# A change to a kernel

A Trainium2 kernel in Tile for eight cores. Each change is traced through the code before it is run; then its result is given, and at the end why.

## The inputs

From the reference program:

~~~python
D_MODEL = 2048
BATCH = 1
SEQ = 256
DEPTH = 1
HEAD_DIM = 128
SB_HEADS = 8
NSA_HEADS = 8
NSA_KV_GROUPS = 2
NSA_HPG = NSA_HEADS // NSA_KV_GROUPS
CMP_BLOCK = 32
CMP_STRIDE = 16
SLC_BLOCK = 64
N_SELECT = 16
WINDOW = 512
Q_BLOCK = 128
SLC_Q_BLOCK = 64
D_FF = 5632
NORM_EPS = 1e-6
NEG_INF = -1e30
FORCED_SCORE = 1e9
IN_SIZES = ([SB_HEADS * HEAD_DIM] * 3 + [NSA_HEADS * HEAD_DIM]
            + [NSA_KV_GROUPS * HEAD_DIM] * 6 + [3 * NSA_HEADS, 2 * D_MODEL])
IN_COLS = sum(IN_SIZES)
kernel_name = "hybrid_stickbreaking_nsa_macaron_block"
_drawn_inputs = setup_float32
def setup_float32(seed: int = 0) -> dict:
    key = jax.random.key(0)
    ks = jax.random.split(key, 22)
    f32 = jnp.float32
    L = DEPTH
    dense = lambda k, shape, fan_in: jax.random.normal(k, shape, f32) * fan_in ** -0.5
    gain = lambda k: 1.0 + 0.02 * jax.random.normal(k, (L, D_MODEL), f32)
    return {
        "x": jax.random.normal(ks[0], (BATCH, SEQ, D_MODEL), f32),
        "ffn1_pre_g": gain(ks[1]),
        "ffn1_w_in": dense(ks[2], (L, D_MODEL, 2 * D_FF), D_MODEL),
        "ffn1_w_out": dense(ks[3], (L, D_FF, D_MODEL), D_FF),
        "ffn1_post_g": gain(ks[4]),
        "mix_pre_g": gain(ks[5]),
        "w_in": dense(ks[6], (L, D_MODEL, IN_COLS), D_MODEL),
        "cmp_pos_k": 0.02 * jax.random.normal(ks[7], (L, CMP_BLOCK, HEAD_DIM), f32),
        "cmp_k_w1": dense(ks[8], (L, CMP_BLOCK * HEAD_DIM, HEAD_DIM), CMP_BLOCK * HEAD_DIM),
        "cmp_k_w2": dense(ks[9], (L, HEAD_DIM, HEAD_DIM), HEAD_DIM),
        "cmp_pos_v": 0.02 * jax.random.normal(ks[10], (L, CMP_BLOCK, HEAD_DIM), f32),
        "cmp_v_w1": dense(ks[11], (L, CMP_BLOCK * HEAD_DIM, HEAD_DIM), CMP_BLOCK * HEAD_DIM),
        "cmp_v_w2": dense(ks[12], (L, HEAD_DIM, HEAD_DIM), HEAD_DIM),
        "w_branch_sb": dense(ks[13], (L, SB_HEADS * HEAD_DIM, D_MODEL), SB_HEADS * HEAD_DIM),
        "w_branch_nsa": dense(ks[14], (L, NSA_HEADS * HEAD_DIM, D_MODEL), NSA_HEADS * HEAD_DIM),
        "w_out": dense(ks[15], (L, D_MODEL, D_MODEL), D_MODEL),
        "mix_post_g": gain(ks[16]),
        "ffn2_pre_g": gain(ks[17]),
        "ffn2_w_in": dense(ks[18], (L, D_MODEL, 2 * D_FF), D_MODEL),
        "ffn2_w_out": dense(ks[19], (L, D_FF, D_MODEL), D_FF),
        "ffn2_post_g": gain(ks[20]),
    }
def setup_float32(seed=0):
    import zlib
    import numpy as np
    out = dict(_drawn_inputs(seed))
    spreads = {}
    factors = {'ffn1_pre_g': 3.527,
     'ffn1_post_g': 5.35,
     'mix_pre_g': 3.046,
     'cmp_pos_k': 28.971,
     'cmp_pos_v': 27.742,
     'mix_post_g': 12.349,
     'ffn2_pre_g': 19.716,
     'ffn2_post_g': 36.948}
    for name, (base, spread) in spreads.items():
        noise = np.random.default_rng([zlib.crc32(name.encode()), seed]).standard_normal(out[name].shape)
        drawn = base * np.exp(spread * noise) if base else spread * noise
        out[name] = __import__('jax').numpy.asarray(drawn.astype(out[name].dtype))
    for name, factor in factors.items():
        out[name] = (out[name] * factor).astype(out[name].dtype)
    return out
def setup_inputs():
    return {k: jnp.asarray(v).astype(jnp.bfloat16) for k, v in setup_float32(0).items()}
~~~

## The kernel

This version passes the check below. Parts that the changes do not touch are left out, as marked.

~~~python
import numpy as np
import ml_dtypes
import concourse.bass as bass
import concourse.tile as tile
from concourse import mybir
bf = mybir.dt.bfloat16
f32 = mybir.dt.float32
A = mybir.AluOpType
AF = mybir.ActivationFunctionType
AX = mybir.AxisListType.X
ET = mybir.EngineType
NB = ml_dtypes.bfloat16
ALL = ("core_a", "core_b", "hbm")
SCALE = 128.0 ** -0.5
NEG = -1e30
EPS = 1e-6
def input_shard_spec():
    c2 = (None, None, ALL)
    c1 = (None, ALL)
    r1 = (None, ALL, None)
    return {
        "ffn2_w_out": c2, "w_branch_sb": c2, "w_branch_nsa": c2, "w_out": c2,
        "ffn1_post_g": c1, "mix_pre_g": c1, "mix_post_g": c1, "ffn2_pre_g": c1, "ffn2_post_g": c1,
        "ffn1_w_out": r1, "cmp_k_w1": r1, "cmp_v_w1": r1, "cmp_pos_k": r1, "cmp_pos_v": r1,
    }
def _common_table():
    i = np.arange(128)
    ident = np.eye(128)
    negtri = -(i[:, None] > i[None, :]).astype(np.float64)
    negones = -np.ones((128, 128))
    past = (i[:, None] < i[None, :]).astype(np.float64)
    negm = np.where(past > 0, 0.0, NEG)
    return np.concatenate([ident, negtri, negones, past, negm], axis=1).astype(NB)
def _sel_table():
    t = np.zeros((128, 4))
    for r in range(8):
        for i, w in enumerate((1.0, 1.0, 2.0, 1.0)):
            t[4 * r + i, i] = w / 2048
    return t.astype(NB)
def _head_table():
# ... lines 41 to 53 left out
    return out.astype(NB)
def kernel(tc, ins, outs):
    nc = tc.nc
    with tc.sbuf_pool(name="sb", bufs=1) as sb, tc.psum_pool(name="ps", bufs=1) as pp:
        with tc.manual_schedule(engines={ET.PE, ET.SP, ET.Activation, ET.DVE, ET.Pool}):
            _body(tc, nc, sb, pp, ins, outs)
def _body(tc, nc, sb, pp, ins, outs):
    x_in = ins["x"][0]
    out = outs[0][0]
    V, S, P = nc.vector, nc.scalar, nc.tensor
# ... lines 64 to 67 left out
    def st(shape, dt=f32, name="t", tag="", bufs=None):
        names[name] = names.get(name, 0) + 1
        return sb.tile(shape, dt, name=f"{name}_{names[name]}", tag=tag, bufs=bufs)
    def ps(tag="mm", dt=f32):
        names["ps"] = names.get("ps", 0) + 1
        n = {"mm": 4, "y": 2, "st": 2}[tag]
        return pp.tile([128, 512 if dt == f32 else 1024], dt, name=f"ps_{names['ps']}", tag="p" + tag, bufs=n)
    begun = set()
    def mm(o, l, r, start, stop):
        first = o.tensor.name not in begun
        begun.add(o.tensor.name)
        P.matmul(o, l, r, start=first, stop=stop, skip_group_check=True)
    class Stream:
        def __init__(self, items):
            self.items = items
        def fill(self, n=None):
            n = len(self.items) if n is None else n
            for it in self.items[:n]:
                it()
            self.items = self.items[n:]
# ... lines 88 to 98 left out
    pw = ps("st")
    for i in range(5):
        mm(pw[:], warm[:, 0:128], warm[:], True, True)
    nc.scalar.dma_start(out=cst[:, 128:640], in_=common[:, 128:640])
    gst2 = st([16, 128], bf, "gst2")
    row = 0
    for nm in ("ffn1_post_g", "mix_pre_g", "mix_post_g", "ffn2_pre_g"):
        nc.scalar.dma_start(out=gst2[row:row + 2, :], in_=ins[nm][0].rearrange("(k p) -> k p", p=128))
        row += 2
    for nm in ("cmp_pos_k", "cmp_pos_v"):
        nc.scalar.dma_start(out=gst2[row:row + 4, :], in_=ins[nm][0])
        row += 4
    pid = nc.sync.partition_id()
    vpid = nc.vector.partition_id()
    ident, negtri, negones = cst[:, 0:128], cst[:, 128:256], cst[:, 256:384]
    past, negm = cst[:, 384:512], cst[:, 512:640]
    eps = st([128, 1], f32, "eps")
    V.memset(eps[:], EPS)
    one = st([128, 1], f32, "one")
    V.memset(one[:], 1.0)
    sel = st([128, 4, 128], f32, "sel")
    selrow = st([128, 4], bf, "selrow")
    nc.scalar.dma_start(out=selrow[:], in_=nc.inline_tensor(_sel_table(), "sel_tab")[:, :])
    ones1f = st([128, 128], f32, "ones1f")
    V.memset(ones1f[:], 1.0)
    h1 = st([128, 16, 256], bf, "h1", tag="h8")
    queue = []
    issued = []
    WINDOW = 4
    def load(dst, src):
        d = nc.sync.dma_start(out=dst, in_=src)
        if len(issued) >= WINDOW:
            tc.add_manual_dep(d.ins, issued[-WINDOW].ins.name,
                              mybir.DependencyInfo(mybir.DependencyClass.Sync, mybir.DependencyReason.DATA),
                              reason="pace")
        issued.append(d)
        return d
    def load_wi(w_in):
        wa = st([128, 16, 2, 256], bf, "wia", tag="wia")
        v = w_in[0].rearrange("(k p) (t c) -> p k t c", p=128, t=2)
        for k in range(0, 16, 4):
            for t in range(2):
                load(wa[:, k:k + 4, t, :], v[:, k:k + 4, t, bass.ds(pid * 704, 256)])
        return wa
    def load_wb(w_in):
        wb = st([128, 16, 960], bf, "wib", tag="wib")
        v = w_in[0].rearrange("(k p) (t c) -> p k t c", p=128, t=2)
        for k in range(0, 16, 2):
            for t in range(2):
                load(wb[:, k:k + 2, t * 512:t * 512 + 448], v[:, k:k + 2, t, bass.ds(pid * 704 + 256, 448)])
        return wb
    def load_wo(w_out):
        wo = st([128, 44, 256], bf, "wo", tag="wo")
        v = w_out[0].rearrange("(r q) c -> q r c", q=704)
        for m in range(5):
            for r in range(0, 8, 4):
                load(wo[:, m * 8 + r:m * 8 + r + 4, :], v[m * 128:(m + 1) * 128, r:r + 4, :])
        v2 = w_out[0].rearrange("(j o q) c -> q j o c", q=704, o=2)
        for o in range(2):
            load(wo[o * 64:(o + 1) * 64, 40:44, :], v2[640:704, :, o, :])
        return wo
    xo = st([128, 2, 256], bf, "xo", tag="kT")
    wa1 = load_wi(ins["ffn1_w_in"])
    nc.sync.dma_start(out=xo[:], in_=x_in.rearrange("(h p) c -> p h c", p=128)[:, :, bass.ds(pid * 256, 256)])
    htab = st([128, 336], bf, "htab")
    nc.sync.dma_start(out=htab[:], in_=heads[bass.ds(pid, 1), :, :].rearrange("o p c -> p (o c)"))
    wb1 = load_wb(ins["ffn1_w_in"])
# ... lines 166 to 174 left out
    mw = ins["w_in"][0].rearrange("(k p) c -> p k c", p=128)
# ... lines 176 to 188 left out
    for i, nm in enumerate(("k", "v")):
        load(cw1[:, i], ins[f"cmp_{nm}_w1"][0].rearrange("(i d) h -> d i h", d=128))
        load(cw2[:, i], ins[f"cmp_{nm}_w2"][0])
    gpost = st([128, 256], bf, "gpost")
    nc.sync.dma_start(out=gpost[:], in_=ins["ffn2_post_g"][0].partition_broadcast(128))
    act = st([128, 48, 256], bf, "act", tag="act")
    xh1 = st([128, 2, 8, 2, 128], bf, "xh1")
    stats = [st([128, 128], f32, f"stats{i}") for i in range(4)]
    cpart = st([128, 8, 60], f32, "cpart")
    fstat = [st([128, 8, 1], f32, f"fstat{i}") for i in range(2)]
    gv = st([128, 40], f32, "gv")
    p0 = ps("st", bf)
    P.transpose(p0[:, 0:16], gst[:], ident[0:16, 0:16])
    V.tensor_copy(gv[:, 0:16], p0[:, 0:16])
    g1, gp1, gn1, gp2, gn2 = gv[:, 0:16], gv[:, 16:18], gv[:, 18:20], gv[:, 20:22], gv[:, 22:24]
    sq4 = st([128, 2, 2], f32, "sq4")
    junk = st([128, 1024], bf, "junk", tag="junk")
    for c in range(2):
        for h in range(2):
            pt = ps("mm", bf)
            for i in range(8):
                f = c * 8 + i
                P.transpose(pt[:, i * 128:(i + 1) * 128], xt[:, h, f * 128:(f + 1) * 128], ident)
            V.tensor_tensor(h1[:, c * 8:(c + 1) * 8, h * 128:(h + 1) * 128], pt[:].rearrange("p (a b) -> p a b", a=8),
                            g1[:, c * 8:(c + 1) * 8].unsqueeze(2).to_broadcast([128, 8, 128]), op=A.mult)
            S.activation(junk[:], xt[:, h, c * 1024:(c + 1) * 1024], AF.Square, accum_out=sq4[:, c, h:h + 1])
    ssum = st([128, 2], f32, "ssum")
    V.tensor_tensor(ssum[:], sq4[:, 0], sq4[:, 1], op=A.add)
    rst = st([128, 2], f32, "rst")
    S.activation(rst[:], ssum[:], AF.Ln, bias=eps[:], scale=1.0 / 2048)
    S.activation(rst[:], rst[:], AF.Exp, scale=-0.5)
    diag = st([128, 2, 128], f32, "diag", tag="xg", bufs=2)
    for h in range(2):
        V.tensor_scalar(diag[:, h], ident, rst[:, h:h + 1], None, op0=A.mult)
    R1 = st([128, 256], f32, "R1", tag="xgp", bufs=2)
    for t in stats:
        V.memset(t[:], 0.0)
    with tc.collective(replica_groups=[list(range(8))],
                       shared_outs=[act[:], xh1[:], cpart[:], *[s[:] for s in stats], *[f[:] for f in fstat]],
                       sems=60) as cc:
        nsem = [0]
        def send(dst, src, pat="R p f -> S p R f"):
            sem = cc.sems[nsem[0]]
            nsem[0] += 1
            inc = cc.remote_dma_broadcast_einops(dst, src, remote_sem=sem, repeat=pat)
            cc.wait_inc(sem, inc, acquire=[dst])
        def scatter(dst, src):
            sem = cc.sems[nsem[0]]
            nsem[0] += 1
            inc = cc.remote_dma_broadcast_einops(dst, src, remote_sem=sem, rearrange="R p S f -> S p R f")
            cc.wait_inc(sem, inc, acquire=[dst])
        def silu_mul(pg, pu, R, o, shape):
            t1 = st(shape, f32, "t1", tag="t1", bufs=2)
            V.tensor_tensor(t1[:], pg, R, op=A.mult)
            tcl = st(shape, f32, "tcl", tag="tcl", bufs=2)
            V.tensor_scalar(tcl[:], t1[:], -40.0, None, op0=A.max)
            S.activation(tcl[:], tcl[:], AF.Exp, scale=-1.0)
            S.activation(tcl[:], tcl[:], AF.Ln, bias=one[:shape[0]])
            S.activation(tcl[:], tcl[:], AF.Exp, scale=-1.0)
            t2 = st(shape, f32, "t2", tag="t2", bufs=2)
            V.tensor_tensor(t2[:], pu, R, op=A.mult)
            V.tensor_tensor(t1[:], t1[:], t2[:], op=A.mult)
            last = lambda: V.tensor_tensor(o, t1[:], tcl[:], op=A.mult)
            return last
        def unit_w(wa, wb, m, k):
            if m < 2:
                return [wa[:, k, t, m * 128:(m + 1) * 128] for t in range(2)]
            if m < 5:
                return [wb[:, k, t * 512 + (m - 2) * 128:t * 512 + (m - 1) * 128] for t in range(2)]
            return [wb[:, k, 384:512]]
        def join_rest(wb, k=0, n=16):
            V.tensor_copy(wb[:, k:k + n, 448:512], wb[:, k:k + n, 896:960])
        def unit_mm(pu, wa, wb, m, rhs, T, ks):
            for k in ks:
                for t, w in enumerate(unit_w(wa, wb, m, k)):
                    mm(pu[:, t * T:(t + 1) * T], w, rhs(k), k == 0, k == 15)
        def silu_own(pu, m):
            if m < 5:
                silu_mul(pu[:, 0:256], pu[:, 256:512], R1[:], act[:, 40 + m], [128, 256])()
            else:
                silu_mul(pu[0:64, 0:256], pu[64:128, 0:256], R1[0:64], act[0:64, 45], [64, 256])()
        pending = []
        def flush():
            while pending:
                pending.pop(0)()
        def unit_out(pu, m, R, T, off):
            if m < 5:
                a = st([128, T], bf, "au", tag="au", bufs=3)
                last = silu_mul(pu[:, 0:T], pu[:, T:2 * T], R, a[:], [128, T])
                dst = act[:, m * 8:(m + 1) * 8, off:off + T]
            else:
                a = st([64, T], bf, "ar", tag="ar", bufs=2)
                last = silu_mul(pu[0:64, 0:T], pu[64:128, 0:T], R[0:64], a[:], [64, T])
                dst = act[0:64, 40:48, off:off + T]
            flush()
            def done():
                last()
                send(dst, a[:])
            pending.append(done)
        def stack_rem(off, T):
            v = act[:, 40:48, off:off + T].rearrange("p (j o) t -> p o j t", o=2)
            V.tensor_copy(v[64:128, 0], v[0:64, 1])
        def wrow(kk):
            return kk if kk < 40 else 40 + (kk - 40) // 2
        def unit_ks(m):
            return range(m * 8, m * 8 + 8) if m < 5 else range(40, 48, 2)
        V.memset(act[64:128, 45], 0.0)
        rhs1 = lambda k: h1[:, k, :]
        pu = [ps("y"), ps("y")]
        for k0 in range(0, 16, 4):
            for m in range(2):
                unit_mm(pu[m], wa1, wb1, m, rhs1, 256, range(k0, k0 + 4))
            if k0 == 8:
                pR = ps("st")
                for h in range(2):
                    mm(pR[:, h * 128:(h + 1) * 128], ones1f[:], diag[:, h], True, True)
                S.copy(R1[:], pR[:, 0:256])
        for m in range(2):
            silu_own(pu[m], m)
        pu = {m: ps("mm") for m in (5, 2, 3, 4)}
        for k0 in range(0, 8, 2):
            for m in (2, 3, 4):
                unit_mm(pu[m], wa1, wb1, m, rhs1, 256, (k0, k0 + 1))
        join_rest(wb1)
        for m in (2, 5, 3, 4):
            unit_mm(pu[m], wa1, wb1, m, rhs1, 256, range(0 if m == 5 else 8, 16))
            silu_own(pu[m], m)
        wm = st([128, 16, 2, 256], bf, "wm", tag="wia")
        for b in range(2):
            for k in range(0, 16, 4):
                load(wm[:, k:k + 4, b, :], mw[:, k:k + 4, bass.ds(pid * 256 + 5656 + b * 2048, 256)])
        wbr = st([128, 2, 8, 256], bf, "wbr", tag="x8")
        for b, nm in enumerate(("w_branch_sb", "w_branch_nsa")):
            for k in range(0, 8, 4):
                load(wbr[:, b, k:k + 4], ins[nm][0].rearrange("(k p) c -> p k c", p=128)[:, k:k + 4])
        wov = st([128, 16, 256], bf, "wov", tag="h8")
        for k in range(0, 16, 4):
            load(wov[:, k:k + 4], ins["w_out"][0].rearrange("(k p) c -> p k c", p=128)[:, k:k + 4])
        p0 = ps("st", bf)
        P.transpose(p0[:, 0:16], gst2[:], ident[0:16, 0:16])
        V.tensor_copy(gv[:, 16:32], p0[:, 0:16])
        V.tensor_scalar(gv[:, 16:18], gv[:, 16:18], 0.5, None, op0=A.mult)
        V.tensor_copy(sel[:], selrow[:].unsqueeze(2).to_broadcast([128, 4, 128]))
        po = ps("st", bf)
        for h in range(2):
            for c in range(2):
                P.transpose(po[:, (c * 2 + h) * 128:(c * 2 + h + 1) * 128], xo[:, h, c * 128:(c + 1) * 128], ident)
        xown = st([128, 2, 256], f32, "xown", tag="xres", bufs=2)
        V.tensor_copy(xown[:].rearrange("p a b -> p (a b)"), po[:, 0:512])
        def bc2(ap):
            return ap.unsqueeze(1).to_broadcast([128, 2, 128])
# ... lines 340 to 344 left out
        class Bd:
            def __init__(self, h, sidx, gp, gn, xprev, xdst, xh):
# ... lines 347 to 350 left out
                self.xg = st([128, 2, 128], f32, "xg", tag="xg", bufs=2)
                self.xgp = st([128, 2, 128], f32, "xgp", tag="xgp", bufs=2)
                self.xsq = st([128, 2, 128], bf, "xsq", tag="xsq", bufs=2)
                if h == 0:
                    V.tensor_tensor(wcol[:, 0:2, 1:2], gp.unsqueeze(2), gp.unsqueeze(2), op=A.mult)
                for c in range(2):
                    V.tensor_scalar(self.xg[:, c], self.xprev[:, c], gn[:, c:c + 1], None, op0=A.mult)
                    V.tensor_scalar(self.xgp[:, c], self.xprev[:, c], gp[:, c:c + 1], None, op0=A.mult)
                S.activation(self.xsq[:], self.xprev, AF.Square)
            def squares(self, y):
                self.y = y = y[:, 0:256].rearrange("p (c t) -> p c t", c=2)
                self.sq = st([128, 2, 128], bf, "sq", tag="sq", bufs=2)
                S.activation(self.sq[:], y, AF.Square)
                self.xy = st([128, 2, 128], bf, "xy", tag="xy", bufs=2)
                V.tensor_tensor(self.xy[:], y, self.xgp[:], op=A.mult)
            def rows(self):
                p = ps("st")
                for c in range(2):
                    mm(p[:, 0:128], wcol[:, 3], self.xsq[:, c], c == 0, False)
                for c in range(2):
                    mm(p[:, 0:128], wcol[:, c], self.sq[:, c], False, False)
                for c in range(2):
                    mm(p[:, 0:128], wcol[:, 2], self.xy[:, c], False, c == 1)
                r = st([4, 128], f32, "srow", tag="srow", bufs=2)
                V.tensor_copy(r[:], p[0:4, 0:128])
                send(self.s[0:32, :], r[:], "R p f -> S (R p) f")
                self.t = st([128, 2, 128], f32, "bt", tag="bt", bufs=2)
                self.tg = st([128, 2, 128], f32, "btg", tag="btg", bufs=2)
                for c in range(2):
                    V.tensor_scalar(self.tg[:, c], self.y[:, c], self.gp[:, c:c + 1], self.gn[:, c:c + 1], op0=A.mult, op1=A.mult)
                for c in range(2):
                    V.tensor_scalar(self.t[:, c], self.y[:, c], self.gp[:, c:c + 1], None, op0=A.mult)
            def apply(self):
                p = ps("st")
                for i in range(4):
                    mm(p[:, i * 128:(i + 1) * 128], sel[:, i], self.s[:], True, True)
                r = st([128, 128], f32, "br", tag="br", bufs=2)
                S.activation(r[:], p[:, 0:128], AF.Ln, bias=eps[:])
                S.activation(r[:], r[:], AF.Exp, scale=-0.5)
                V.tensor_tensor(self.tg[:], self.tg[:], bc2(r[:]), op=A.mult)
                xb = st([128, 2, 128], bf, "xb", tag="xb", bufs=2)
                V.tensor_tensor(xb[:], self.tg[:], self.xg[:], op=A.add)
                send(self.xh, xb[:].rearrange("p c t -> p (c t)"))
                u = st([128, 128], f32, "bu", tag="bu", bufs=2)
                V.tensor_tensor(u[:], p[:, 128:256], r[:], op=A.mult)
                V.tensor_tensor(u[:], u[:], p[:, 256:384], op=A.add)
                V.tensor_tensor(u[:], u[:], r[:], op=A.mult)
                V.tensor_tensor(u[:], u[:], p[:, 384:512], op=A.add)
                V.tensor_scalar(u[:], u[:], 0.0, None, op0=A.max)
                self.R = st([128, 128], f32, "Rn", tag="Rn", bufs=2)
                S.activation(self.R[:], u[:], AF.Ln, bias=eps[:])
                S.activation(self.R[:], self.R[:], AF.Exp, scale=-0.5)
                V.tensor_tensor(self.t[:], self.t[:], bc2(r[:]), op=A.mult)
                V.tensor_tensor(self.x, self.t[:], self.xprev, op=A.add)
            def rtok(self):
                Rt = st([128, 1], f32, "Rt", tag="Rt", bufs=2)
                j = st([128, 128], f32, "rj", tag="bu", bufs=2)
                V.scalar_tensor_tensor(j[:], self.R[:], 1.0, ident, op0=A.mult, op1=A.mult, accum_out=Rt[:])
                return Rt
        yrecv = [act[:, 8 * h:8 * h + 8] for h in range(2)]
        ysend = [act[:, 16 + 8 * h:24 + 8 * h] for h in range(2)]
        def part_mm(bank, h, g, ks):
            out = []
            for k in ks:
                for c in range(4):
                    out.append(lambda k=k, c=c: mm(bank[:, c * 128:(c + 1) * 128], wo1[:, k, g * 512 + c * 128:g * 512 + (c + 1) * 128],
                                                   act[:, 40 + k, h * 128:(h + 1) * 128], False, False))
            return Stream(out)
        def part_out(bank, h, g):
            dst = ysend[h][:, 2 * g:2 * g + 2].rearrange("p s f -> p (s f)")
            (V.tensor_copy if g % 2 else S.copy)(dst, bank[:])
            if g == 3:
                scatter(yrecv[h], ysend[h])
        def part_sum(h):
            y = ps("y")
            for r in range(8):
                mm(y[:, 0:256], ident, yrecv[h][:, r], r == 0, r == 7)
            return y
        x1 = st([128, 2, 256], f32, "x1", tag="xres", bufs=2)
        xhf = lambda h: xh1[:, h].rearrange("p r c t -> p r (c t)")
        bdA = Bd(0, 0, gp1, gn1, xown, x1, xhf(0))
        bdB = Bd(1, 1, gp1, gn1, xown, x1, xhf(1))
        ko = (0, 1, 2, 5, 3, 4)
        b0, b1 = ps("y"), ps("y")
        part_mm(b0, 0, 0, ko[:5]).fill()
        part_mm(b1, 0, 1, ko[:5]).fill()
        part_mm(b0, 0, 0, ko[5:]).fill()
        part_out(b0, 0, 0)
        part_mm(b1, 0, 1, ko[5:]).fill()
        part_out(b1, 0, 1)
        for g in (2, 3):
            bk = ps("mm")
            part_mm(bk, 0, g, ko).fill()
            part_out(bk, 0, g)
        for g in (0, 1):
            bk = ps("mm")
            part_mm(bk, 1, g, ko).fill()
            part_out(bk, 1, g)
        yA = part_sum(0)
        bdA.squares(yA)
        bk = ps("mm")
        m = part_mm(bk, 1, 2, ko)
        m.fill(10)
        bdA.rows()
        m.fill()
        part_out(bk, 1, 2)
        bk = ps("mm")
        part_mm(bk, 1, 3, ko).fill()
        part_out(bk, 1, 3)
        bdA.apply()
        yB = part_sum(1)
        bdB.squares(yB)
        bdB.rows()
        wb2 = load_wb(ins["ffn2_w_in"])
        wo2 = load_wo(ins["ffn2_w_out"])
        qn = st([128, 256], bf, "qn")
        ks = st([128, 256], bf, "ks")
        qs = st([128, 256], bf, "qs")
        vsb = st([128, 2, 128], bf, "vsb")
        gall = st([128, 2, 3], f32, "gall")
        mg = st([128, 2, 4, 128], f32, "mg", tag="mg")
        Rm = [None, None]
        def xk(h, k):
            return xh1[:, h, k // 2, k % 2, :]
        def feat(pt, i, h):
            return Stream([lambda k=k: mm(pt[:, i * 128:(i + 1) * 128], wq[:, k, i, :], xk(h, k), k == 0, k == 15)
                           for k in range(16)])
        def sigm(dst, l):
            V.tensor_scalar(l, l, -40.0, None, op0=A.max)
            S.activation(l, l, AF.Exp, scale=-1.0)
            S.activation(l, l, AF.Ln, bias=one[:])
            S.activation(dst, l, AF.Exp, scale=-1.0)
        kva = [act[:, 0 + 6 * h:6 + 6 * h, :].rearrange("p a b -> p (a b)").rearrange("p (r f) -> p r f", r=8) for h in range(2)]
        oall = [[act[:, 12 + 4 * (2 * b + h):16 + 4 * (2 * b + h), :].rearrange("p a b -> p (a b)").rearrange("p (r f) -> p r f", r=8)
                 for h in range(2)] for b in range(2)]
        mga = [act[:, 28 + 8 * h:36 + 8 * h, :].rearrange("p r (c t) -> p r c t", c=2) for h in range(2)]
        def tokmaj(h, pt):
            return Stream([lambda k=k: mm(pt[:, 0:216], xk(h, k), wt[:, k, :], k == 0, k == 15) for k in range(16)])
        def kv_out(h, pq, pt, R, Rt):
            kvp = st([128, 192], bf, "kvp", tag="kvp", bufs=2)
            V.tensor_tensor(kvp[:, 0:128], pq[:, 0:128], R[:], op=A.mult)
            V.tensor_scalar(kvp[:, 128:192], pt[:, 128:192], Rt[:], None, op0=A.mult)
            send(kva[h], kvp[:])
            V.tensor_scalar(vsb[:, h], pt[:, 0:128], Rt[:], None, op0=A.mult)
            gl = st([128, 24], f32, "gl", tag="gl", bufs=2)
            V.tensor_scalar(gl[:], pt[:, 192:216], Rt[:], None, op0=A.mult)
            return gl
        def gate_out(h, gl):
            sigm(gl[:], gl[:])
            V.tensor_tensor(gl[:], gl[:], htab[:, 288 + 24 * h:312 + 24 * h], op=A.mult)
            V.tensor_reduce(gall[:, h], gl[:].rearrange("p (b h) -> p b h", b=3), axis=AX, op=A.add)
        def q_out(h, pq, R):
            s = slice(h * 128, (h + 1) * 128)
            V.scalar_tensor_tensor(qs[:, s], pq[:, 384:512], SCALE, R[:], op0=A.mult, op1=A.mult)
            V.tensor_tensor(ks[:, s], pq[:, 256:384], R[:], op=A.mult)
            V.scalar_tensor_tensor(qn[:, s], pq[:, 128:256], SCALE, R[:], op0=A.mult, op1=A.mult)
        def merge_mm(h, pt):
            return Stream([lambda i=i, k=k: mm(pt[:, i * 128:(i + 1) * 128], wm[:, k, i // 2, (i % 2) * 128:(i % 2 + 1) * 128],
                                               xk(h, k), k == 0, k == 15) for i in range(4) for k in range(16)])
        def merge_out(h, pt, R):
            V.tensor_tensor(mg[:, h], pt[:].rearrange("p (i t) -> p i t", i=4),
                            R[:].unsqueeze(1).to_broadcast([128, 4, 128]), op=A.mult)
            sigm(mg[:, h], mg[:, h])
        osb = st([128, 2, 128], bf, "osb")
        ons = st([128, 2, 128], bf, "ons")
        class SB:
            def __init__(self, h):
                self.h = h
                self.blk = [(h, True)] + ([(0, False)] if h else [])
                self.n = len(self.blk) * 128
            def z(self):
                self.pz = ps("mm")
                for i, (kh, _) in enumerate(self.blk):
                    mm(self.pz[:, i * 128:(i + 1) * 128], ks[:, kh * 128:(kh + 1) * 128],
                       qs[:, self.h * 128:(self.h + 1) * 128], True, True)
                a = st([128, self.n], f32, "sba", tag=f"sba{self.h}")
                S.activation(a[:], self.pz[:, 0:self.n], AF.Abs)
                S.activation(a[:], a[:], AF.Exp, scale=-1.0)
                S.activation(a[:], a[:], AF.Ln, bias=one[:])
                V.scalar_tensor_tensor(a[:], self.pz[:, 0:self.n], 0.0, a[:], op0=A.max, op1=A.add)
                self.L = st([128, self.n], bf, "sbl", tag=f"sbl{self.h}")
                V.tensor_tensor(self.L[:, 0:128], a[:, 0:128], past, op=A.mult)
                if self.h:
                    V.tensor_copy(self.L[:, 128:256], a[:, 128:256])
                V.tensor_tensor(self.pz[:, 0:self.n], self.pz[:, 0:self.n], a[:], op=A.subtract)
            def suffix(self):
                for i, (_, dg) in enumerate(self.blk):
                    o = self.pz[:, i * 128:(i + 1) * 128]
                    mm(o, negtri, self.L[:, i * 128:(i + 1) * 128], False, False)
                    if dg:
                        mm(o, ident, negm, False, True)
                    else:
                        mm(o, negones, self.L[:, 0:128], False, True)
                self.w = st([128, self.n], bf, "sbw", tag=f"sbw{self.h}")
                S.activation(self.w[:], self.pz[:, 0:self.n], AF.Exp)
            def pv(self):
                p = ps("y")
                for i, (kh, _) in enumerate(self.blk):
                    mm(p[:, 0:128], vsb[:, kh], self.w[:, i * 128:(i + 1) * 128], i == 0, i == len(self.blk) - 1)
                V.tensor_copy(osb[:, self.h], p[:, 0:128])
                send(oall[0][self.h], osb[:, self.h])
        kT = st([128, 2, 256], bf, "kT", tag="kT")
        vT = st([128, 2, 4, 64], bf, "vT")
        vg = vpid // 4
        def own_kv(h):
            V.tensor_copy(kT[:, :, h * 128:(h + 1) * 128], kva[h][:, bass.ds(vg * 4 + 2, 2), 0:128])
            V.tensor_copy(vT[:, h], kva[h][:, bass.ds(vg * 4, 4), 128:192])
        blk = st([128, 2, 4, 2, 15], bf, "blk")
        kcT = st([128, 16], bf, "kcT")
        vc = st([128, 128], bf, "vc")
        gg = st([128, 2, 128], bf, "gg")
        V.memset(gg[:], 0.0)
        full = st([128, 2, 2, 256], bf, "kvfull", tag="junk")
        def gather(h):
            src = kva[h].rearrange("p (g s) f -> p g s f", g=2)
            for s in range(2):
                V.tensor_copy(full[:, s, :, h * 128:(h + 1) * 128], src[:, :, s, 0:128])
        def compress():
            for s in range(2):
                for i in range(4):
                    V.tensor_scalar(blk[:, s, i], full[:, s, :, bass.ds(vpid * 4 + i, 15, 16)],
                                    gv[:, 24 + s * 4 + i:25 + s * 4 + i], None, op0=A.add)
        def compress_mm():
            p = ps("st")
            for s in range(2):
                for i in range(4):
                    mm(p[:, s * 30:(s + 1) * 30], cw1[:, s, i, :], blk[:, s, i].rearrange("p g c -> p (g c)"), i == 0, i == 3)
            c = st([128, 60], f32, "cp")
            V.tensor_copy(c[:], p[:, 0:60])
            send(cpart[:], c[:])
        def compress_act():
            u = st([128, 2, 15], f32, "cu")
            for s in range(2):
                V.tensor_reduce(u[:, s], cpart[:, :, bass.ds(vg * 15 + s * 30, 15)].rearrange("p r c -> p c r"), axis=AX, op=A.add)
            w = st([128, 2, 15], f32, "cw")
            V.tensor_tensor(w[:], u[:], u[:], op=A.mult)
            V.tensor_scalar(w[:], w[:], 0.044715, 1.0, op0=A.mult, op1=A.add)
            V.tensor_tensor(w[:], w[:], u[:], op=A.mult)
            V.tensor_scalar(w[:], w[:], 1.5957691216057308, -40.0, op0=A.mult, op1=A.max)
            S.activation(w[:], w[:], AF.Exp, scale=-1.0)
            S.activation(w[:], w[:], AF.Ln, bias=one[:])
            S.activation(w[:], w[:], AF.Exp, scale=-1.0)
            V.tensor_tensor(gg[:, :, 0:15], u[:], w[:], op=A.mult)
        def compress_w2():
            p = ps("st")
            mm(p[:, 0:15], cw2[:, 0], gg[:, 0, 0:15], True, True)
            mm(p[:, 128:256], gg[:, 1, :], cw2[:, 1], True, True)
            V.tensor_copy(kcT[:, 0:15], p[:, 0:15])
            V.tensor_copy(vc[:], p[:, 128:256])
        class NSA:
            def __init__(self, h):
                self.h = h
                self.n = 128 * (h + 1)
                self.q = qn[:, h * 128:(h + 1) * 128]
                self.nm = st([128, 3], f32, "nm", tag=f"nm{h}")
                self.sm = st([128, 3], f32, "sm", tag=f"sm{h}")
                self.pr = st([128, 2, 256], bf, "pr", tag="pr", bufs=2)
                self.pc = st([128, 128], bf, "pc", tag=f"pc{h}")
                V.memset(self.pc[:], 0.0)
                self.D = st([128, 3, 128], bf, "D", tag=f"D{h}")
                self.pT = st([128, 5, 128], bf, "pT", tag=f"pT{h}")
            def scores(self):
                n = self.n
                p = ps("mm")
                for b in range(2):
                    mm(p[:, b * 256:b * 256 + n], self.q, kT[:, b, 0:n], True, False)
                    mm(p[:, b * 256:b * 256 + n], ident, htab[:, 256 - n:256], False, True)
                v = p[:].rearrange("p (b k) -> p b k", b=2)[:, :, 0:n]
                V.tensor_reduce(self.nm[:, 1:3], v, axis=AX, op=A.max, negate=True)
                for b in range(2):
                    S.activation(self.pr[:, b, 0:n], v[:, b], AF.Exp, bias=self.nm[:, b + 1:b + 2], accum_out=self.sm[:, b + 1:b + 2])
            def cscores(self):
                p = ps("st")
                mm(p[:, 0:15], self.q, kcT[:, 0:15], True, False)
                mm(p[:, 0:15], ident, htab[:, 256 + 16 * self.h:271 + 16 * self.h], False, True)
                V.tensor_reduce(self.nm[:, 0:1], p[:, 0:15], axis=AX, op=A.max, negate=True)
                S.activation(self.pc[:, 0:15], p[:, 0:15], AF.Exp, bias=self.nm[:, 0:1], accum_out=self.sm[:, 0:1])
            def dmat(self, bs):
                r = st([128, 3], f32, "rr", tag="rr", bufs=2)
                V.reciprocal(r[:, bs], self.sm[:, bs])
                V.tensor_tensor(r[:, bs], r[:, bs], gall[:, self.h, bs], op=A.mult)
                for b in range(bs.start, bs.stop):
                    V.tensor_scalar(self.D[:, b], ident, r[:, b:b + 1], None, op0=A.mult)
            def trans(self):
                p = ps("mm")
                nb = self.h + 1
                for b in range(2):
                    for k in range(nb):
                        i = b * nb + k
                        mm(p[:, i * 128:(i + 1) * 128], self.pr[:, b, k * 128:(k + 1) * 128], self.D[:, b + 1], True, True)
                V.tensor_copy(self.pT[:, 0:2 * nb].rearrange("p a b -> p (a b)"), p[:, 0:256 * nb])
            def ctrans(self):
                p = ps("st")
                mm(p[:, 0:128], self.pc[:], self.D[:, 0], True, True)
                V.tensor_copy(self.pT[:, 4], p[:, 0:128])
            def pv1(self):
                self.po = ps("y")
                nb = self.h + 1
                for b in range(2):
                    for k in range(nb):
                        mm(self.po[:, 0:128], vT[:, k, 2 * b:2 * b + 2, :].rearrange("p a b -> p (a b)"),
                           self.pT[:, b * nb + k], b == 0 and k == 0, False)
            def pv2(self):
                mm(self.po[:, 0:128], vc[:], self.pT[:, 4], False, True)
                V.tensor_copy(ons[:, self.h], self.po[:, 0:128])
                send(oall[1][self.h], ons[:, self.h])
        sA, sB = SB(0), SB(1)
        nA, nB = NSA(0), NSA(1)
        pqA, ptA = ps("mm"), ps("mm")
        feat(pqA, 0, 0).fill()
        tokmaj(0, ptA).fill()
        RA = bdA.R
        glA = kv_out(0, pqA, ptA, RA, bdA.rtok())
        f = feat(pqA, 1, 0)
        f.fill(8)
        bdB.apply()
        f.fill()
        feat(pqA, 2, 0).fill()
        gate_out(0, glA)
        feat(pqA, 3, 0).fill()
        q_out(0, pqA, RA)
        pqB, ptB = ps("mm"), ps("mm")
        feat(pqB, 0, 1).fill()
        sA.z()
        tokmaj(1, ptB).fill()
        RB = bdB.R
        glB = kv_out(1, pqB, ptB, RB, bdB.rtok())
        own_kv(0)
        gather(0)
        sA.suffix()
        f = feat(pqB, 1, 1)
        f.fill(8)
        nA.scores()
# ... lines 684 to 686 left out
        nA.dmat(slice(1, 3))
        feat(pqB, 2, 1).fill()
        f = feat(pqB, 3, 1)
        f.fill(8)
        nA.trans()
        f.fill()
        q_out(1, pqB, RB)
        gather(1)
        compress()
        own_kv(1)
        pgA = ps("mm")
        mA = merge_mm(0, pgA)
        mA.fill(12)
        sB.z()
        nA.pv1()
        mA.fill(16)
        compress_mm()
        nB.scores()
        mA.fill(8)
        sB.suffix()
        mA.fill(16)
        sB.pv()
        nB.dmat(slice(1, 3))
        mA.fill()
        pgB = ps("mm")
        mB = merge_mm(1, pgB)
        nB.trans()
        compress_act()
        mB.fill(16)
        nB.pv1()
        compress_w2()
        mB.fill(6)
        nA.cscores()
        nB.cscores()
        nA.dmat(slice(0, 1))
        nB.dmat(slice(0, 1))
        mB.fill(16)
        nA.ctrans()
        nB.ctrans()
        mB.fill(5)
        nA.pv2()
        nB.pv2()
        merge_out(0, pgA, RA)
        mB.fill()
        merge_out(1, pgB, RB)
        wa2 = load_wi(ins["ffn2_w_in"])
        pb = [ps("mm"), ps("mm")]
        def branch_mm(b, h):
            for c in range(2):
                i = b * 2 + c
                for k in range(8):
                    mm(pb[h][:, i * 128:(i + 1) * 128], wbr[:, b, k, c * 128:(c + 1) * 128], oall[b][h][:, k], k == 0, k == 7)
        def merged(h):
            V.tensor_tensor(mg[:, h], mg[:, h], pb[h][:].rearrange("p (i t) -> p i t", i=4), op=A.mult)
            m = st([128, 256], bf, "mgd", tag="mgd", bufs=2)
            mv = mg[:, h].rearrange("p i t -> p (i t)")
            V.tensor_tensor(m[:], mv[:, 0:256], mv[:, 256:512], op=A.add)
            send(mga[h].rearrange("p r c t -> p r (c t)"), m[:])
        def proj(h):
            y = ps("y")
            for k in range(16):
                for c in range(2):
                    mm(y[:, c * 128:(c + 1) * 128], wov[:, k, c * 128:(c + 1) * 128], mga[h][:, k // 2, k % 2, :], k == 0, k == 15)
            return y
        xh2 = xh1
        x2 = st([128, 2, 256], f32, "x2", tag="xres", bufs=2)
        xhf2 = lambda h: xh2[:, h].rearrange("p r c t -> p r (c t)")
        bdA = Bd(0, 2, gp2, gn2, x1, x2, xhf2(0))
        bdB = Bd(1, 3, gp2, gn2, x1, x2, xhf2(1))
        branch_mm(0, 0)
        branch_mm(0, 1)
# ... lines 758 to 761 left out
        yA = proj(0)
        bdA.squares(yA)
        bdA.rows()
        yB = proj(1)
# ... lines 766 to 768 left out
        def xk2(h):
            return lambda k: xh2[:, h, k // 2, k % 2, :]
        def ffn2_unit(h, m):
            pm = ps("mm")
            unit_mm(pm, wa2, wb2, m, xk2(h), 128, range(16))
            return pm
        join_rest(wb2)
        pm0 = ps("mm")
# ... lines 777 to 783 left out
        RB = bdB.R
# ... lines 785 to 794 left out
                    p = ps("st")
# ... lines 796 to 814 left out
        def finish(h, yg):
            r = st([128, 1], f32, "fr", tag="fr", bufs=2)
            V.tensor_reduce(r[:], fstat[h][:].rearrange("p r o -> p o r"), axis=AX, op=A.add)
            S.activation(r[:], r[:], AF.Ln, bias=eps[:], scale=1.0 / 2048)
            S.activation(r[:], r[:], AF.Exp, scale=-0.5)
            fo = st([128, 256], bf, "fo", tag="fo", bufs=2)
            V.scalar_tensor_tensor(fo[:], yg[:], r[:], xtok[:, h], op0=A.mult, op1=A.add)
            send(fin[h], fo[:])
            nc.sync.dma_start(out=out[h * 128:(h + 1) * 128, :], in_=fin[h].rearrange("p r f -> p (r f)"))
# ... lines 824 to 830 left out
~~~

## The check

Each version is built for the chip and then run in the instruction-level simulator with its race detector on. The run must end, and the outputs must be finite and agree with the reference within bounds. A version can fail by a data race, a semaphore race, a deadlock, NaN or inf, wrong values, a read of memory that it has not written, or a refusal by the build. The simulator fills memory that was never written with NaN and refuses most reads of bytes that still belong to an earlier tile. Tile gives a tile its slot at its first write; tiles of one tag take their slots in the order in which the code first writes them, while other ready work may be reordered; a deadlock over slots is found when the kernel is built.

## Change 1, to the kernel above

~~~diff
--- before.py
+++ after.py
@@ -124,11 +124,11 @@
     h1 = st([128, 16, 256], bf, "h1", tag="h8")
     queue = []
     issued = []
-    WINDOW = 4
     def load(dst, src):
         d = nc.sync.dma_start(out=dst, in_=src)
-        if len(issued) >= WINDOW:
-            tc.add_manual_dep(d.ins, issued[-WINDOW].ins.name,
+        n = 4 if len(issued) < 36 else 3
+        if len(issued) >= n:
+            tc.add_manual_dep(d.ins, issued[-n].ins.name,
                               mybir.DependencyInfo(mybir.DependencyClass.Sync, mybir.DependencyReason.DATA),
                               reason="pace")
         issued.append(d)
@@ -220,7 +220,7 @@
     diag = st([128, 2, 128], f32, "diag", tag="xg", bufs=2)
     for h in range(2):
         V.tensor_scalar(diag[:, h], ident, rst[:, h:h + 1], None, op0=A.mult)
-    R1 = st([128, 256], f32, "R1", tag="xgp", bufs=2)
+    R1 = st([128, 256], f32, "R1", tag="bt", bufs=2)
     for t in stats:
         V.memset(t[:], 0.0)
     with tc.collective(replica_groups=[list(range(8))],
@@ -262,11 +262,12 @@
             for k in ks:
                 for t, w in enumerate(unit_w(wa, wb, m, k)):
                     mm(pu[:, t * T:(t + 1) * T], w, rhs(k), k == 0, k == 15)
-        def silu_own(pu, m):
+        def silu_own(pu, m, hs=(0, 2)):
+            a, b = hs[0] * 128, hs[1] * 128
             if m < 5:
-                silu_mul(pu[:, 0:256], pu[:, 256:512], R1[:], act[:, 40 + m], [128, 256])()
+                silu_mul(pu[:, a:b], pu[:, 256 + a:256 + b], R1[:, a:b], act[:, 40 + m, a:b], [128, b - a])()
             else:
-                silu_mul(pu[0:64, 0:256], pu[64:128, 0:256], R1[0:64], act[0:64, 45], [64, 256])()
+                silu_mul(pu[0:64, a:b], pu[64:128, a:b], R1[0:64, a:b], act[0:64, 45, a:b], [64, b - a])()
         pending = []
         def flush():
             while pending:
@@ -292,6 +293,8 @@
             return kk if kk < 40 else 40 + (kk - 40) // 2
         def unit_ks(m):
             return range(m * 8, m * 8 + 8) if m < 5 else range(40, 48, 2)
+        gg = st([128, 2, 128], bf, "gg")
+        pcs = [st([128, 128], bf, f"pc{h}") for h in range(2)]
         V.memset(act[64:128, 45], 0.0)
         rhs1 = lambda k: h1[:, k, :]
         pu = [ps("y"), ps("y")]
@@ -305,25 +308,6 @@
                 S.copy(R1[:], pR[:, 0:256])
         for m in range(2):
             silu_own(pu[m], m)
-        pu = {m: ps("mm") for m in (5, 2, 3, 4)}
-        for k0 in range(0, 8, 2):
-            for m in (2, 3, 4):
-                unit_mm(pu[m], wa1, wb1, m, rhs1, 256, (k0, k0 + 1))
-        join_rest(wb1)
-        for m in (2, 5, 3, 4):
-            unit_mm(pu[m], wa1, wb1, m, rhs1, 256, range(0 if m == 5 else 8, 16))
-            silu_own(pu[m], m)
-        wm = st([128, 16, 2, 256], bf, "wm", tag="wia")
-        for b in range(2):
-            for k in range(0, 16, 4):
-                load(wm[:, k:k + 4, b, :], mw[:, k:k + 4, bass.ds(pid * 256 + 5656 + b * 2048, 256)])
-        wbr = st([128, 2, 8, 256], bf, "wbr", tag="x8")
-        for b, nm in enumerate(("w_branch_sb", "w_branch_nsa")):
-            for k in range(0, 8, 4):
-                load(wbr[:, b, k:k + 4], ins[nm][0].rearrange("(k p) c -> p k c", p=128)[:, k:k + 4])
-        wov = st([128, 16, 256], bf, "wov", tag="h8")
-        for k in range(0, 16, 4):
-            load(wov[:, k:k + 4], ins["w_out"][0].rearrange("(k p) c -> p k c", p=128)[:, k:k + 4])
         p0 = ps("st", bf)
         P.transpose(p0[:, 0:16], gst2[:], ident[0:16, 0:16])
         V.tensor_copy(gv[:, 16:32], p0[:, 0:16])
@@ -381,11 +365,12 @@
                 for c in range(2):
                     V.tensor_scalar(self.t[:, c], self.y[:, c], self.gp[:, c:c + 1], None, op0=A.mult)
             def apply(self):
-                p = ps("st")
-                for i in range(4):
+                p1, p = ps("st"), ps("st")
+                mm(p1[:, 0:128], sel[:, 0], self.s[:], True, True)
+                for i in range(1, 4):
                     mm(p[:, i * 128:(i + 1) * 128], sel[:, i], self.s[:], True, True)
                 r = st([128, 128], f32, "br", tag="br", bufs=2)
-                S.activation(r[:], p[:, 0:128], AF.Ln, bias=eps[:])
+                S.activation(r[:], p1[:, 0:128], AF.Ln, bias=eps[:])
                 S.activation(r[:], r[:], AF.Exp, scale=-0.5)
                 V.tensor_tensor(self.tg[:], self.tg[:], bc2(r[:]), op=A.mult)
                 xb = st([128, 2, 128], bf, "xb", tag="xb", bufs=2)
@@ -407,6 +392,26 @@
                 j = st([128, 128], f32, "rj", tag="bu", bufs=2)
                 V.scalar_tensor_tensor(j[:], self.R[:], 1.0, ident, op0=A.mult, op1=A.mult, accum_out=Rt[:])
                 return Rt
+        x1 = st([128, 2, 256], f32, "x1", tag="xres", bufs=2)
+        xhf = lambda h: xh1[:, h].rearrange("p r c t -> p r (c t)")
+        bdA = Bd(0, 0, gp1, gn1, xown, x1, xhf(0))
+        bdB = Bd(1, 1, gp1, gn1, xown, x1, xhf(1))
+        V.memset(gg[:], 0.0)
+        for t in pcs:
+            V.memset(t[:], 0.0)
+        pu = {m: ps("mm") for m in (5, 2, 3, 4)}
+        for k0 in range(0, 8, 2):
+            for m in (2, 3, 4):
+                unit_mm(pu[m], wa1, wb1, m, rhs1, 256, (k0, k0 + 1))
+        join_rest(wb1)
+        def unit_half(m, h):
+            a = h * 128
+            for k in range(0 if m == 5 else 8, 16):
+                for t, w in enumerate(unit_w(wa1, wb1, m, k)):
+                    mm(pu[m][:, t * 256 + a:t * 256 + a + 128], w, h1[:, k, a:a + 128], False, False)
+            silu_own(pu[m], m, (h, h + 1))
+        for m in (2, 5, 3, 4):
+            unit_half(m, 0)
         yrecv = [act[:, 8 * h:8 * h + 8] for h in range(2)]
         ysend = [act[:, 16 + 8 * h:24 + 8 * h] for h in range(2)]
         def part_mm(bank, h, g, ks):
@@ -426,10 +431,6 @@
             for r in range(8):
                 mm(y[:, 0:256], ident, yrecv[h][:, r], r == 0, r == 7)
             return y
-        x1 = st([128, 2, 256], f32, "x1", tag="xres", bufs=2)
-        xhf = lambda h: xh1[:, h].rearrange("p r c t -> p r (c t)")
-        bdA = Bd(0, 0, gp1, gn1, xown, x1, xhf(0))
-        bdB = Bd(1, 1, gp1, gn1, xown, x1, xhf(1))
         ko = (0, 1, 2, 5, 3, 4)
         b0, b1 = ps("y"), ps("y")
         part_mm(b0, 0, 0, ko[:5]).fill()
@@ -439,28 +440,40 @@
         part_mm(b1, 0, 1, ko[5:]).fill()
         part_out(b1, 0, 1)
         for g in (2, 3):
-            bk = ps("mm")
+            bk = ps("y")
             part_mm(bk, 0, g, ko).fill()
             part_out(bk, 0, g)
-        for g in (0, 1):
+        for m in (2, 5, 3, 4):
+            unit_half(m, 1)
+        wm = st([128, 16, 2, 256], bf, "wm", tag="wia")
+        for b in range(2):
+            for k in range(0, 16, 4):
+                load(wm[:, k:k + 4, b, :], mw[:, k:k + 4, bass.ds(pid * 256 + 5656 + b * 2048, 256)])
+        wbr = st([128, 2, 8, 256], bf, "wbr", tag="x8")
+        for b, nm in enumerate(("w_branch_sb", "w_branch_nsa")):
+            for k in range(0, 8, 4):
+                load(wbr[:, b, k:k + 4], ins[nm][0].rearrange("(k p) c -> p k c", p=128)[:, k:k + 4])
+        wov = st([128, 16, 256], bf, "wov", tag="h8")
+        for k in range(0, 16, 4):
+            load(wov[:, k:k + 4], ins["w_out"][0].rearrange("(k p) c -> p k c", p=128)[:, k:k + 4])
+        yA = part_sum(0)
+        bdA.squares(yA)
+        b0, b1 = ps("mm"), ps("mm")
+        m = part_mm(b0, 1, 0, ko[:5])
+        m.fill(10)
+        bdA.rows()
+        m.fill()
+        m = part_mm(b1, 1, 1, ko[:5])
+        part_mm(b0, 1, 0, ko[5:]).fill()
+        part_out(b0, 1, 0)
+        m.fill()
+        part_mm(b1, 1, 1, ko[5:]).fill()
+        part_out(b1, 1, 1)
+        bdA.apply()
+        for g in (2, 3):
             bk = ps("mm")
             part_mm(bk, 1, g, ko).fill()
             part_out(bk, 1, g)
-        yA = part_sum(0)
-        bdA.squares(yA)
-        bk = ps("mm")
-        m = part_mm(bk, 1, 2, ko)
-        m.fill(10)
-        bdA.rows()
-        m.fill()
-        part_out(bk, 1, 2)
-        bk = ps("mm")
-        part_mm(bk, 1, 3, ko).fill()
-        part_out(bk, 1, 3)
-        bdA.apply()
-        yB = part_sum(1)
-        bdB.squares(yB)
-        bdB.rows()
         wb2 = load_wb(ins["ffn2_w_in"])
         wo2 = load_wo(ins["ffn2_w_out"])
         qn = st([128, 256], bf, "qn")
@@ -558,8 +571,6 @@
         blk = st([128, 2, 4, 2, 15], bf, "blk")
         kcT = st([128, 16], bf, "kcT")
         vc = st([128, 128], bf, "vc")
-        gg = st([128, 2, 128], bf, "gg")
-        V.memset(gg[:], 0.0)
         full = st([128, 2, 2, 256], bf, "kvfull", tag="junk")
         def gather(h):
             src = kva[h].rearrange("p (g s) f -> p g s f", g=2)
@@ -605,8 +616,7 @@
                 self.nm = st([128, 3], f32, "nm", tag=f"nm{h}")
                 self.sm = st([128, 3], f32, "sm", tag=f"sm{h}")
                 self.pr = st([128, 2, 256], bf, "pr", tag="pr", bufs=2)
-                self.pc = st([128, 128], bf, "pc", tag=f"pc{h}")
-                V.memset(self.pc[:], 0.0)
+                self.pc = pcs[h]
                 self.D = st([128, 3, 128], bf, "D", tag=f"D{h}")
                 self.pT = st([128, 5, 128], bf, "pT", tag=f"pT{h}")
             def scores(self):
@@ -657,8 +667,15 @@
         sA, sB = SB(0), SB(1)
         nA, nB = NSA(0), NSA(1)
         pqA, ptA = ps("mm"), ps("mm")
-        feat(pqA, 0, 0).fill()
-        tokmaj(0, ptA).fill()
+        f = feat(pqA, 0, 0)
+        f.fill(4)
+        yB = part_sum(1)
+        bdB.squares(yB)
+        f.fill()
+        t = tokmaj(0, ptA)
+        t.fill(2)
+        bdB.rows()
+        t.fill()
         RA = bdA.R
         glA = kv_out(0, pqA, ptA, RA, bdA.rtok())
         f = feat(pqA, 1, 0)
@@ -669,6 +686,8 @@
         gate_out(0, glA)
         feat(pqA, 3, 0).fill()
         q_out(0, pqA, RA)
+        pgA = ps("mm")
+        merge_mm(0, pgA).fill()
         pqB, ptB = ps("mm"), ps("mm")
         feat(pqB, 0, 1).fill()
         sA.z()
@@ -694,40 +713,35 @@
         gather(1)
         compress()
         own_kv(1)
-        pgA = ps("mm")
-        mA = merge_mm(0, pgA)
-        mA.fill(12)
+        pgB = ps("mm")
+        mB = merge_mm(1, pgB)
+        mB.fill(6)
         sB.z()
         nA.pv1()
-        mA.fill(16)
+        mB.fill(10)
         compress_mm()
         nB.scores()
-        mA.fill(8)
+        mB.fill(8)
         sB.suffix()
-        mA.fill(16)
+        mB.fill(10)
         sB.pv()
         nB.dmat(slice(1, 3))
-        mA.fill()
-        pgB = ps("mm")
-        mB = merge_mm(1, pgB)
+        mB.fill(10)
         nB.trans()
         compress_act()
-        mB.fill(16)
+        merge_out(0, pgA, RA)
+        mB.fill(10)
         nB.pv1()
         compress_w2()
-        mB.fill(6)
         nA.cscores()
         nB.cscores()
         nA.dmat(slice(0, 1))
         nB.dmat(slice(0, 1))
-        mB.fill(16)
+        mB.fill()
         nA.ctrans()
         nB.ctrans()
-        mB.fill(5)
         nA.pv2()
         nB.pv2()
-        merge_out(0, pgA, RA)
-        mB.fill()
         merge_out(1, pgB, RB)
         wa2 = load_wi(ins["ffn2_w_in"])
         pb = [ps("mm"), ps("mm")]
~~~

### Trace

1. The diff, in order.
 - `load`: the pace distance is 4 up to 36 issued loads, then 3.
 - `R1`: tag `xgp` becomes `bt`.
 - `silu_own`: gains `hs`, a token-half column range.
 - `gg` and `pcs`: created earlier, their memsets moved.
 - Units 2 to 5 of FFN1 and the `wm`/`wbr`/`wov` loads: moved down.
 - `apply`: two `st` banks, `p1` and `p`.
 - `x1`, `bdA`, `bdB`: made before those units; `unit_half` added.
 - Half-0 groups 2 and 3: banks tagged `y`.
 - Half-1 partials: reordered round `bdA.rows` and `bdA.apply`.
 - `part_sum(1)`, `bdB.squares`, `bdB.rows`: moved into the first `feat`/`tokmaj`.
 - `merge_mm(0)`: issued whole before `pqB`; `merge_mm(1)` spread over attention; `merge_out(0)` earlier.

2. Pacing. At length 36 the new load waits on `issued[-3]`, that is index 33; at length 4 it waits on index 0. Every edge points to an earlier DMA on the same issuing queue, so no cycle arises. Lines 166 to 188 are left out, and whether they name `WINDOW` cannot be seen.

3. `R1` slots. Does `bt` block? `R1` takes one of two `bt` slots at `S.copy(R1[:], ...)`. `bdA.rows` takes the other for `self.t`. `bdB.rows` needs the first slot back; the last reads of `R1` are the half-1 silus, which precede even `bdA.rows`. Both tiles are 1024 bytes per partition. With `R1` out of `xgp`, `bdA.xgp` and `bdB.xgp` take its two slots at once. `bdB.xg` needs `diag` released; its readers are the `pR` matmuls at `k0 == 8`, already issued. No stall remains.

4. Early `Bd`. It reads `gp1`/`gn1` (`gv[:, 16:20]`) and `xown`. `V.tensor_copy(gv[:, 16:32], p0[:, 0:16])`, the 0.5 scaling and the `xown` copy all precede it. `wcol` is presumably set up in left-out lines above the class, whose place relative to the class is unchanged. `x1` is only first written in `apply`.

5. PSUM accumulation in `unit_half`. For m = 2, k 0 to 7 runs over all 512 columns; only the first matmul has `start=True`, through `begun`. Half 0 then adds k 8 to 15 to columns 0:128 and 256:384, and half 1 to 128:256 and 384:512. Each column gets k 0 to 15 once. For m = 5 the first matmul, in half 0, clears the bank's bits and writes 0:128. Half 1 writes 128:256 with start false. Could those columns accumulate stale data? The Trainium skill's PSUM page says a first matmul clears the bits of the whole 2 KiB bank on the quadrants written, and a matmul without it overwrites where the bit is clear. M is 128, so all quadrants are covered; the first write lands clean and k 1 to 15 add.

6. Reads amid accumulation. `silu_own(pu[2], 2, (0, 1))` reads the bank on DVE; `unit_half(2, 1)` writes that bank later. Is that a bank conflict? They touch one tile, and Tile serializes two engines on one bank within a tensor. The absent stop flag has no effect on hardware by the PSUM page.

7. `silu_own` operands. For h = 1, m = 3: gate `pu[:, 128:256]`, up `pu[:, 384:512]`, `R1[:, 128:256]`, output `act[:, 43, 128:256]`, shape [128, 128]; all agree. For m = 5: `pu[0:64, 128:256]`, `pu[64:128, 128:256]`, shape [64, 128]. Each DVE op has one PSUM input at most. `join_rest(wb1)` fills columns 448:512 before m = 5 reads 384:512.

8. Do the partials see their activations? `part_mm(…, 0, …)` reads `act[:, 40+k, 0:128]`: units 0 and 1 were done whole, 2 to 5 in half 0, and the upper half of slot 45 by the memset. Half-1 partials come after `unit_half(m, 1)`. `wov` (tag `h8`) is loaded after the last read of `h1`; `wb2` after the last read of `wb1`; `wo2` after the last `part_mm`. `wm` needs only units 0 and 1 done.

9. Banks `y`, two. `pu[0]`, `pu[1]`, `b0`, `b1`, group 2, group 3, then `yA`: each predecessor is released by a copy already in order. `yA` lives to the end of `bdA.rows`; `yB` to the end of `bdB.rows`. In attention `nA.po` is held, `sB.pv` comes and goes, then `nB.po`: two at most.

10. Banks `st`, two. `apply` now wants both. The `rows` bank is released by `V.tensor_copy(r[:], p[0:4, 0:128])` before the stats send that `apply` awaits, and no other `st` tile is open there. `p1` columns 0:128 are written by `sel[:, 0]`; `p` columns 128:512 by i = 1 to 3; the reads match. The second pair's `apply` lies in left-out lines, so its neighbours cannot be checked.

11. Banks `mm`, four. The `pu` tiles fill all four, which is why half-0 groups use `y`. Later: `pgA` is written after `kv_out(0)` freed `ptA` and `q_out(0)` freed `pqA`. Next `pqB`, `sA.pz`, `ptB`: four live with `pgA`. `kv_out(1)` frees `ptB` and `sA.suffix` frees `pz` before `nA.scores`. Would strict rotation give `nA.scores` the bank of `pgA`? Slots come from a free pool, so any free bank serves. Then `pgA`, `pgB`, `sB.pz`, `nB.scores` make four, after `q_out(1)` and the `pT` copy freed theirs; `nB.trans` follows the exps of `sB.suffix` and `nB.scores`. No cycle.

12. Cross-core reuse of `act`. `kva[0]` is blocks 0:6, over `yrecv[0]`. A sender has waited on every core's half-0 `xb`, each after that core's `part_sum(0)`. `part_sum(1)` is now later: can a remote write hit `yrecv[1]`, blocks 8:16, while it is being read? `kva[1]` (6:12) needs half-1 `xh1` from all cores, hence all `part_sum(1)` done. `oall[0][0]` (12:16) is the sharper case: `sA.z` follows `feat(pqB, 0, 1)` on PE, whose matmuls complete in program order by the TensorE page and read half-1 `xh1` from all cores. The write is ordered.

13. Sends. Same number of sends, the same order on every core, one fresh semaphore each. `xb` of half 0 now precedes the half-1 scatter and does not wait for it, and `part_sum(1)` waits for a scatter that every core issues before it needs half-1 data.

14. Merge counts. `merge_mm` has 64 items; `pgB` gets 6+10+8+10+10+10 = 54, then the rest before `merge_out(1)`. `wa2` replaces `wm` after all 64. `wm` loads stand before `merge_mm(0)` in SP order. `xh1` is overwritten only after later stats from every core.

15. `gg` and `pcs` are zeroed once before `compress_act` and `cscores` write columns 0:15; sizes are the same, so space does not grow.

16. No fault is found. The riskiest access is the remote write of `oall[0][0]` over `yrecv[1]`, closed by `sA.z` following `feat(pqB, 0, 1)`. Residual doubt is in bank pressure and the left-out lines. A pass is forecast.

Verdict before the run: it passes the check (chance of passing: 86 in 100).

### Result

The version passed the check.

## Why change 1 passed

A near version deadlocked:

~~~text
concourse.bass_interp.DeadlockException: Deadlock detected!
Tile xgp_2_417 (needed by I-420, InstTensorScalarPtr from kernel.py::342) is waiting for a slot of tag 'xgp' of pool 'sb' (bufs=2); all of that tag's slots are held by R1_1_285, xgp_1_408.
Tile wov_1_816 (needed by I-817, InstDMACopy from kernel.py::128) is waiting for a slot of tag 'h8' of pool 'sb' (bufs=1); all of that tag's slots are held by h1_1_141.
If the tiles on a line above must be live at the same time, raise bufs= for their tag or give some of them another tag.
[cut]
~~~

From that version to this one:

~~~diff
--- before.py
+++ after.py
@@ -221,5 +221,5 @@
     for h in range(2):
         V.tensor_scalar(diag[:, h], ident, rst[:, h:h + 1], None, op0=A.mult)
-    R1 = st([128, 256], f32, "R1", tag="xgp", bufs=2)
+    R1 = st([128, 256], f32, "R1", tag="bt", bufs=2)
     for t in stats:
         V.memset(t[:], 0.0)
~~~

The Bd move was most exposed at tile slots. `bdA` and `bdB` are now built before the halves of units 2 to 5, whose `silu_own` still reads `R1`. Each `Bd` writes a tile tagged `xgp`, `bufs=2`.

In the near version `R1` shares that tag. `R1_1_285` and `xgp_1_408` fill both slots, so `xgp_2_417` cannot get one. `R1` is released only after the `silu_own` reads, and these stand behind the blocked `V.tensor_scalar(self.xgp[:, c], ...)` in the vector engine's program order. `xgp_1` is released only after `bdA.squares`, later still. The message names this tag and both holders. Its second line, `wov_1_816` waiting for `h1_1_141`, is likely a consequence: half 1 of `unit_half` still reads `h1`.

The line `R1 = st([128, 256], f32, "R1", tag="bt", bufs=2)` prevents it. The next `bt` tiles are `bdA.t` and `bdB.t`, written in `rows`. `bdA.t` takes the second slot. By the first write of `bdB.t`, `R1`'s slot is free again: every read of `R1` precedes `bdA.rows`.

The rule comes from the message and the check's text: a tile takes a slot at its first write and waits while all slots of its tag are held. The kernel that stood before the change ran all `silu_own` calls before making either `Bd`.

The trace in hindsight. The forecast was right. Step 3 decided it: it puts `R1` in `bt`, gives both `xgp` slots to the two `Bd` objects, and places the last read of `R1` before `bdA.rows`. It did not say that the old tag would deadlock, and step 16 ranked a remote write above it.

Step 9 is false in "each predecessor is released by a copy": `pu[0]` and `pu[1]` are released by the `V.tensor_tensor` reads in `silu_own`. Step 2 is false in "Lines 166 to 188 are left out": the `mw =` line between the gaps is printed. Step 14 is false in "before `merge_mm(0)` in SP order": the `wm` loads are issued by `nc.sync`, but `merge_mm` issues matmuls on the tensor engine, so the loads stand before it in code order.

Steps 2, 4 and 10 leaned on left-out lines, step 4 with "presumably". The pass settles the open doubt over bank pressure for the build and the simulator only; behaviour on a chip is not run.

To carry over. When code that first writes tiles of a shared tag is moved ahead of the last reads of another tile in that tag, count the tag's slots in order of first write and check that no needed release stands behind the write that waits for it.
